# Bidirectional gated attention and convolution block with modulated norms and feed-forward

A Trainium2 kernel in Tile, and a series of changes to it. Each change is traced through the code, then its result is given.

The kernel normalises and modulates 256 context and 512 latent tokens into hT, then runs four attention heads, a 31-tap convolution branch and a feed-forward of eight groups. Every large matmul uses a high and a low F32R part of each operand, and `mm3` adds three products in PSUM, whose eight banks are shared by tags "b" and "a" with four slots each. Statistics of convolution tiles are queued as `lnstat` closures that `pump` traces later, and modulation columns are built one per `mod()` call in modc. Head outputs, convolution tiles and early gates go through DRAM tiles hd, cdr and sd between the stages. Tile orders all readers and writers, and a tile waits for a slot of its tag until the earlier tile's accessors are done.

## The inputs

The reference program's inputs, by name, type and shape:

~~~text
x: float32 [1, 512, 1024]
c: float32 [1, 1024]
ctx: float32 [1, 256, 1024]
c_ctx: float32 [1024]
w_mod: float32 [1, 1024, 6144]
b_mod: float32 [1, 6144]
norm1_g: float32 [1, 1024]
w_in: float32 [1, 1024, 12304]
mlstm_gate_b: float32 [1, 16]
qk_conv_w: float32 [1, 5, 4096]
conv_dw_w: float32 [1, 31, 1024]
conv_ln_g: float32 [1, 1024]
conv_ln_b: float32 [1, 1024]
w_conv_out: float32 [1, 1024, 1024]
mlstm_norm_g: float32 [1, 2048]
w_mlstm_out: float32 [1, 2048, 1024]
w_out: float32 [1, 1024, 1024]
norm2_g: float32 [1, 1024]
w_ff1: float32 [1, 1024, 4096]
w_ff2: float32 [1, 4096, 1024]
final_g: float32 [1024]
~~~

## The kernel

This version passes the check below. Parts that the changes do not touch are left out, as marked.

~~~python
from collections import deque
from contextlib import ExitStack
import concourse.bass as bass
from concourse import mybir
from concourse._compat import with_exitstack
from concourse.masks import make_identity
F32 = mybir.dt.float32
F32R = mybir.dt.float32r
AF = mybir.ActivationFunctionType
ALU = mybir.AluOpType
P = 128
D = 1024
KT = D // P
T = 512
C = 256
TOK = C + T
NT = T // P
H = 4
HD = 512
FF = 4096
NFF = FF // P
NS = 6
NX = 3
NE = 3
NWM = 4
LOWP = 800
EPS = 1e-6
NEG = -1e30
KS = HD ** -0.5
O_BM = 0
O_G1 = O_BM + 48
O_G2 = O_G1 + KT
O_LG = O_G2 + KT
O_LB = O_LG + KT
O_MG = O_LB + KT
O_GB = O_MG + 16
O_QK = O_GB + 1
O_DW = O_QK + 32 * 5
NCOL = O_DW + KT * 31
@with_exitstack
def block(ctx, tc, a, out):
    nc = tc.nc
    mm = nc.tensor.matmul
    cst = ctx.enter_context(tc.tile_pool(name="cst", bufs=1))
    wp = ctx.enter_context(tc.tile_pool(name="wp", bufs=4))
    hp = ctx.enter_context(tc.tile_pool(name="hp", bufs=8))
    dr = ctx.enter_context(tc.tile_pool(name="dr", bufs=1, space=bass.MemoryType.DRAM))
    col = cst.tile([P, NCOL], F32, name="col")
    ident = cst.tile([P, P], F32, name="ident")
    make_identity(nc, ident)
    ones = cst.tile([P, P], F32, name="ones")
    nc.gpsimd.memset(ones, 1.0)
    nhalf = cst.tile([P, 8], F32, name="nhalf")
    nc.gpsimd.memset(nhalf, -0.5)
    epsc = cst.tile([P, 1], F32, name="epsc")
    nc.gpsimd.memset(epsc, EPS)
    modc = cst.tile([P, 6, KT], F32, name="modc")
    affc = cst.tile([P, KT], F32, name="affc")
    zm = cst.tile([P, 8, 64], F32, name="zm")
    lns = [cst.tile([P, T], F32, name=f"lns{i}") for i in range(2)]
    def ccol(o, n=1):
        return col[:, o:o + n]
    def rstd_(dst, ms, n):
        nc.gpsimd.tensor_scalar(out=dst, in0=ms, scalar1=1.0, scalar2=EPS, op0=ALU.mult, op1=ALU.add)
        nc.gpsimd.tensor_tensor(out=dst, in0=dst, in1=nhalf[:, :n], op=ALU.pow)
    def rstd2(sq):
        nc.gpsimd.tensor_scalar(out=sq[:, 2:3], in0=sq[:, 0:1], scalar1=sq[:, 1:2], scalar2=EPS, op0=ALU.add, op1=ALU.add)
        nc.gpsimd.tensor_tensor(out=sq[:, 3:4], in0=sq[:, 2:3], in1=nhalf[:, :1], op=ALU.pow)
    def wraw(nm="wraw"):
        return wp.tile([P, D], F32, tag="wraw", name=nm, bufs=3)
    wlast = [None]
    mlast = [None]
    def wpiece(src, shape, scale=None, pin=lambda e, f: f()):
        k, n = shape
        raw = wraw()
        hi = wp.tile([P, D], F32R, tag="whi", name="whi")
        lo = wp.tile([P, D], F32R, tag="wlo", name="wlo")
        s = slice(0, k * n)
        nc.sync.dma_start(out=raw[:, s], in_=src)
        if scale is not None:
            nc.vector.tensor_tensor(out=raw, in0=raw, in1=scale, op=ALU.mult)
        pin("act", lambda: nc.scalar.copy(out=hi[:, s], in_=raw[:, s]))
        wlast[0] = pin("dve", lambda: nc.vector.tensor_tensor(out=lo[:, s], in0=raw[:, s], in1=hi[:, s].bitcast(F32),
                                                              op=ALU.subtract))
        return (hi[:, s].rearrange("p (k n) -> p k n", k=k), lo[:, s].rearrange("p (k n) -> p k n", k=k))
    def mm3(dst, l, r, start, stop):
        mm(dst, lhsT=l[0], rhs=r[0], start=start, stop=False)
        mm(dst, lhsT=l[0], rhs=r[1], start=False, stop=False)
        mlast[0] = mm(dst, lhsT=l[1], rhs=r[0], start=False, stop=stop)
    def split(hi, lo, src):
        nc.scalar.copy(out=hi, in_=src)
        return nc.vector.tensor_tensor(out=lo, in0=src, in1=hi.bitcast(F32), op=ALU.subtract)
    hT = [hp.tile([P, 2, TOK], F32R, tag="h", name=f"hT{k}") for k in range(KT)]
    def hsl(k, lo_, n):
        return hT[k][:, 0, lo_:lo_ + n], hT[k][:, 1, lo_:lo_ + n]
    def projT(dst, w, base, width):
        o = 0
        while o < width:
            n = min(512, width - o)
            for k in range(KT):
                mm3(dst[:, o:o + n], (w[0][:, k, :], w[1][:, k, :]), hsl(k, base + o, n), k == 0, k == KT - 1)
            o += n
    def projN(dsts, w, kp, base):
        for t, dst in enumerate(dsts):
            for kk in range(2):
                k = 2 * kp + kk
                mm3(dst, hsl(k, base + t * P, P), (w[0][:, kk, :], w[1][:, kk, :]), k == 0, k == KT - 1)
    cdr = dr.tile([KT, P, T], F32, name="cdr")
    hd = dr.tile([16, P, T], F32, name="hd")
    Hd = dr.tile([64, TOK], F32, name="Hd")
    sd = dr.tile([NS + NX + NE, P, T], F32, name="sd")
    queue = deque()
    def pump(n):
        while n > 0 and queue:
            queue.popleft()()
            n -= 1
    with ExitStack() as hs:
        hq2 = hs.enter_context(tc.tile_pool(name="hq2", bufs=2))
        hqa = hs.enter_context(tc.tile_pool(name="hqa", bufs=1))
        hq = hs.enter_context(tc.tile_pool(name="hq", bufs=1))
        p0s = ExitStack()
        p0 = p0s.enter_context(tc.tile_pool(name="p0", bufs=1))
        p0b = p0s.enter_context(tc.tile_pool(name="p0b", bufs=2))
        ps = ctx.enter_context(tc.tile_pool(name="ps", bufs=4, space=bass.MemoryType.PSUM))
        def bank(nm):
            return ps.tile([P, 512], F32, tag="b", name=nm, bufs=4)
        def bank_a(nm):
            return ps.tile([P, 512], F32, tag="a", name=nm, bufs=4)
        def crow(src, nm):
            r_ = p0.tile([P, D], F32, name=nm)
            nc.sync.dma_start(out=r_[0:1, :], in_=src)
            for n in range(2):
                nn = slice(n * 512, (n + 1) * 512)
                pc = bank("pcr")
                mm(pc, lhsT=ones[0:1, :], rhs=r_[0:1, nn], start=True, stop=True)
                slu = nc.scalar.activation(out=r_[:, nn], in_=pc, func=AF.Silu)
            return r_, slu
        pins = {}
        def pin(e, f):
            if e in pins:
                with tc.issue_after(pins[e].ins):
                    pins[e] = f()
            else:
                pins[e] = f()
            return pins[e]
        cL, pins["act"] = crow(a["c"][0:1, :], "cL")
        ssq = p0.tile([P, 6], F32, name="ssq")
        rs = p0.tile([P, 6], F32, name="rs")
        def xload(t):
            xt = p0.tile([P, D], F32, name=f"xt{t}")
            src = a["ctx"][t * P:(t + 1) * P, :] if t < 2 else a["x"][(t - 2) * P:(t - 1) * P, :]
            nc.sync.dma_start(out=xt, in_=src)
            return xt
        def xstat(t, xt, dve=False):
            junk = p0.tile([P, D], F32, tag=f"jnk{int(dve)}", name="junk")
            acc = ssq[:, t:t + 1]
            if dve:
                pin("dve", lambda: nc.vector.scalar_tensor_tensor(out=junk, in0=xt, scalar=1.0 / D, in1=xt, op0=ALU.mult,
                                                                  op1=ALU.mult, accum_out=acc))
            else:
                pin("act", lambda: nc.scalar.activation(out=junk, in_=xt, func=AF.Square, scale=1.0 / 32.0, accum_out=acc))
            rstd_(rs[:, t:t + 1], ssq[:, t:t + 1], 1)
        def xscale(t, xt, n):
            return nc.vector.tensor_scalar(out=xt[:, :n], in0=xt[:, :n], scalar1=rs[:, t:t + 1], scalar2=None,
                                           op0=ALU.mult)
        m1 = p0.tile([P, 2, KT, 2], F32, name="m1")
        def modload(j, parts=(1, 0)):
            r = {}
            for s in parts:
                raw = p0.tile([P, D], F32, tag="wm", name="wm", bufs=NWM)
                nc.sync.dma_start(out=raw, in_=a["wmt"][s, j])
                r[s] = raw
            return r
        def moddot1(j, c, cv, raw, s):
            return nc.vector.scalar_tensor_tensor(out=raw, in0=raw, scalar=1.0, in1=cv, op0=ALU.mult, op1=ALU.mult,
                                                  accum_out=m1[:, c, j, s:s + 1])
        def moddot(j, c, cv, raws=None):
            raws = raws or modload(j)
            for s in (1, 0):
                moddot1(j, c, cv, raws[s], s)
            modaff(j, c)
        def modaff(j, c):
            for s in (1, 0):
                nc.vector.tensor_scalar(out=m1[:, c, j, s:s + 1], in0=m1[:, c, j, s:s + 1],
                                        scalar1=ccol(O_BM + s * KT + j), scalar2=None, op0=ALU.add)
            return nc.vector.tensor_scalar(out=m1[:, c, j, 1:2], in0=m1[:, c, j, 1:2], scalar1=1.0,
                                           scalar2=ccol(O_G1 + j), op0=ALU.add, op1=ALU.mult)
        def hmake(j, c, pt, tl, o, p=lambda e, f: f()):
            n = len(tl) * P
            for i, xt in enumerate(tl):
                p("pe", lambda: nc.tensor.transpose(pt[:, i * P:(i + 1) * P], xt[:, j * P:(j + 1) * P], ident))
            hf = p0b.tile([P, T], F32, tag="hf", name="hf")
            hi, lo = hT[j][:, 0, o:o + n], hT[j][:, 1, o:o + n]
            p("act", lambda: nc.scalar.activation(out=hf[:, :n], in_=pt[:, :n], func=AF.Identity,
                                                  scale=m1[:, c, j, 1:2], bias=m1[:, c, j, 0:1]))
            p("act", lambda: nc.scalar.copy(out=hi, in_=hf[:, :n]))
            p("dve", lambda: nc.vector.tensor_tensor(out=lo, in0=hf[:, :n], in1=hi.bitcast(F32), op=ALU.subtract))
# ... lines 198 to 210 left out
        def products(j, w, rng):
            for i in rng:
                mm3(sacc[i], (w[0][:, i, :], w[1][:, i, :]), hsl(j, C, T), j == 0, j == KT - 1)
            pins["pe"] = mlast[0]
        def xrest(t):
            x_ = xl[t][:, 3 * P:]
            pin("act", lambda: nc.scalar.activation(out=x_, in_=x_, func=AF.Copy, scale=rs[:, t + 2:t + 3]))
        wn = wpiece(a["was"][0], (NS, P), pin=pin)
        hmake(0, 0, bank("pt"), xl, C, pin)
        for j in range(KT):
            w = wn
            if j < KT - 1:
                wn = wpiece(a["was"][j + 1], (NS, P), pin=off if j else pin)
                moddot(j + 1, 0, cL)
            if j == 0:
# ... lines 226 to 228 left out
            if j < KT - 1:
                hmake(j + 1, 0, bank("pt"), xl, C, (lambda e, f: pin(e, f) if e == "pe" else f()) if j else pin)
            if j == 0:
                xrest(2)
# ... lines 233 to 235 left out
        for t in range(2):
            junk = p0.tile([P, D], F32, tag="jnk0", name="junk")
            nc.scalar.activation(out=junk, in_=xc[t], func=AF.Square, scale=1.0 / 32.0, accum_out=ssq[:, t:t + 1])
            rstd_(rs[:, t:t + 1], ssq[:, t:t + 1], 1)
            xscale(t, xc[t], D)
        cC, _ = crow(a["cc"][0:1, :], "cC")
        for i in range(NS):
            so = p0b.tile([P, T], F32, tag="hf", name="so")
            nc.scalar.activation(out=so, in_=sacc[i], func=AF.Sigmoid)
            nc.sync.dma_start(out=sd[i], in_=so)
        side = deque()
        def tick():
            if side:
                side.popleft()()
        def ctxpart(j):
            moddot(j, 1, cC)
            hmake(j, 1, bank("ptc"), xc, 0)
        for j in range(KT):
            side.append(lambda j=j: ctxpart(j))
        pools = {}
        def gates():
            with tc.tile_pool(name="p1", bufs=1) as p1:
                w = wpiece(a["wg"], (KT, P))
                Gc, Gl = bank_a("Gc"), bank_a("Gl")
                projT(Gc, w, 0, C)
                projT(Gl, w, C, T)
                msk = p1.tile([64, TOK], F32, name="msk")
                nc.sync.dma_start(out=msk, in_=a["msk"])
                one64 = p1.tile([64, TOK], F32, name="one64")
                nc.gpsimd.memset(one64, 1.0)
                Gs = p1.tile([P, TOK], F32, name="Gs")
                for r in range(4):
                    R = slice(32 * r, 32 * r + 32)
# ... lines 269 to 272 left out
                zi = p1.tile([64, TOK], F32, name="zi")
                nc.scalar.copy(out=zi, in_=Gs[64:128, :])
                zf = Gs[0:64, :]
                L = p1.tile([64, TOK], F32, name="L")
# ... lines 277 to 280 left out
                LM = p1.tile([64, TOK], F32, name="LM")
                nc.vector.tensor_tensor(out=LM, in0=L, in1=msk, op=ALU.mult)
                Fr = p1.tile([64, TOK], F32, name="Fr")
                Qp = p1.tile([64, TOK + 2], F32, name="Qp")
                Mx = p1.tile([64, TOK], F32, name="Mx")
# ... lines 286 to 292 left out
                Hs = p1.tile([64, TOK], F32, name="Hs")
                Z = p1.tile([64, 2, T], F32, name="Z")
# ... lines 295 to 299 left out
                def finish():
                    pz = bank("pz")
                    for i in range(8):
                        nc.tensor.transpose(pz[:, i * 64:(i + 1) * 64], Z[:, i // 4, (i % 4) * P:(i % 4 + 1) * P],
                                            ident[0:64, 0:64])
                    nc.scalar.copy(out=zm.rearrange("p a b -> p (a b)"), in_=pz)
                return finish, p1
        def qk_tile(h, i, which, hi, lo):
            f = (16 if which == "k" else 0) + 4 * h + i
            w = wpiece(a["wqk"][f], (KT, P))
            raw = hq2.tile([P, 774], F32, tag="craw", name="craw")
            acc = hq2.tile([P, 770], F32, tag="cacc", name="cacc")
# ... lines 312 to 337 left out
        def glu_steps(j):
            up = hq2.tile([P, 8, 94], F32, tag="up", name="up")
            u = up[:, :, 15:79]
            def step(s):
                w = wpiece(a["wglu"][s, j], (KT, P))
                pg = bank("pg")
                projT(pg, w, C, T)
                pv = pg.rearrange("p (r c) -> p r c", r=8)
                if s:
                    nc.gpsimd.memset(up[:, :, 0:15], 0.0)
                    nc.gpsimd.memset(up[:, :, 79:94], 0.0)
                    nc.scalar.activation(out=u, in_=pv, func=AF.Sigmoid)
                else:
                    nc.vector.tensor_tensor(out=u, in0=pv, in1=u, op=ALU.mult)
                    conv31(j, up)
                tick()
            return [lambda: step(1), lambda: step(0)]
        def glu_tile(j):
            for st in glu_steps(j):
                st()
        def conv31(j, up):
            acc = hqa.tile([P, T], F32, tag="ca", name="ca", bufs=2)
            accv = acc.rearrange("p (r c) -> p r c", r=8)
            def tap(d):
                w_ = ccol(O_DW + 31 * j + d)
                if d == 0:
                    nc.scalar.activation(out=accv, in_=up[:, :, 0:64], func=AF.Copy, scale=w_)
                else:
                    nc.vector.scalar_tensor_tensor(out=accv, in0=up[:, :, d:d + 64], scalar=w_, in1=accv,
                                                   op0=ALU.mult, op1=ALU.add)
            with tc.high_priority(offset=-LOWP):
                for d in range(31):
                    tap(d)
            queue.append(lambda: lnstat(j, acc, up.rearrange("p r c -> p (r c)")[:, :T]))
        ln = {"m0": hqa.tile([P, T], F32, name="lnm0"), "s1": lns[0], "s2": lns[1]}
        def lnstat(j, acc, sq):
            if j == 0:
                pm0 = bank("pm0")
                mm(pm0, lhsT=ones, rhs=acc, start=True, stop=True)
                nc.scalar.activation(out=ln["m0"], in_=pm0, func=AF.Copy, scale=1.0 / P)
            nc.vector.tensor_tensor(out=acc, in0=acc, in1=ln["m0"], op=ALU.subtract)
            nc.sync.dma_start(out=cdr[j], in_=acc)
            if j == 0:
                nc.scalar.copy(out=ln["s1"], in_=acc)
                nc.scalar.activation(out=ln["s2"], in_=acc, func=AF.Square)
            else:
                nc.scalar.activation(out=sq, in_=acc, func=AF.Square)
                nc.vector.tensor_tensor(out=ln["s1"], in0=ln["s1"], in1=acc, op=ALU.add)
                nc.vector.tensor_tensor(out=ln["s2"], in0=ln["s2"], in1=sq, op=ALU.add)
        def lnfinish():
            mu, rv = ln["s1"], ln["s2"]
            p1_, p2_ = bank("ps1"), bank("ps2")
            mm(p1_, lhsT=ones, rhs=ln["s1"], start=True, stop=True)
            mm(p2_, lhsT=ones, rhs=ln["s2"], start=True, stop=True)
            nc.scalar.activation(out=mu, in_=p1_, func=AF.Copy, scale=1.0 / D)
            sq = hq2.tile([P, T], F32, tag="cacc", name="sq")
            nc.scalar.activation(out=sq, in_=mu, func=AF.Square)
            nc.vector.scalar_tensor_tensor(out=rv, in0=p2_, scalar=1.0 / D, in1=sq, op0=ALU.mult, op1=ALU.subtract)
            nc.vector.tensor_scalar(out=rv, in0=rv, scalar1=0.0, scalar2=None, op0=ALU.max)
            nc.scalar.activation(out=rv, in_=rv, func=AF.Sqrt, bias=epsc)
            nc.vector.reciprocal(out=rv, in_=rv)
        def ab_early(i):
            w = wpiece(a["wab"][i - NS], (KT, P))
            pg = bank("pab")
            projT(pg, w, C, T)
            so = hq2.tile([P, T], F32, tag="cacc", name="so")
            nc.scalar.activation(out=so, in_=pg, func=AF.Sigmoid)
            nc.sync.dma_start(out=sd[i], in_=so)
            tick()
        def k_proj(h):
            khi = pools["kv"].tile([P, 4, TOK], F32R, tag="kvh", name="khi")
            klo = pools["kv"].tile([P, 4, TOK], F32R, tag="kvl", name="klo")
            for i in range(4):
                qk_tile(h, i, "k", khi, klo)
            return khi, klo
        def q_proj(h):
            qhi = hq.tile([P, 4, T], F32R, tag="qh", name="qhi")
            qlo = hq.tile([P, 4, T], F32R, tag="ql", name="qlo")
            for i in range(4):
                qk_tile(h, i, "q", qhi, qlo)
            return qhi, qlo
        def p5_steps(h):
            sg = hq.tile([P, NT, HD], F32, tag="sg", name="sg")
            acc = []
            def step(kp):
                if kp == 0:
                    acc.extend(bank("p5") for _ in range(NT))
                projN(acc, wpiece(a["wp5"][h, kp], (2, HD)), kp, C)
                if kp == 3:
                    for t in range(NT):
                        nc.scalar.copy(out=sg[:, t, :], in_=acc[t])
            return sg, deque([lambda kp=kp: step(kp) for kp in range(4)])
        def attend(h, he, he2, khi, klo, qhi, qlo, more, mid):
            sg, p5 = p5_steps(h)
            def scores(t):
                sp = bank_a("spc"), bank_a("spl")
                tt = slice(t * P, (t + 1) * P)
                for x_, (o, n) in enumerate(((0, C), (C, T))):
                    for i in range(4):
                        mm3(sp[x_][:, :n], (qhi[:, i, tt], qlo[:, i, tt]),
                            (khi[:, i, o:o + n], klo[:, i, o:o + n]), i == 0, i == 3)
                return sp
# ... lines 440 to 443 left out
            for t in range(NT):
# ... lines 445 to 454 left out
                den = he2.tile([P, 4], F32, tag="den", name="den")
                E = []
                for d in range(2):
                    r = 32 * d + 4 * t + h
                    e = pools["E"].tile([P, TOK], F32, tag=f"E{d}", name=f"E{d}")
# ... lines 460 to 475 left out
                dn = he2.tile([P, 2], F32, tag="dn", name="dn")
# ... lines 477 to 481 left out
                pm_ = he.tile([P, TOK], F32, tag="pm_", name="pm_")
                nc.vector.tensor_scalar(out=pm_[:, :dg + P], in0=E[0][:, :dg + P], scalar1=dn[:, 0:1],
                                        scalar2=None, op0=ALU.mult)
                for o, n in ((0, C), (dg, P)):
                    nc.vector.scalar_tensor_tensor(out=pm_[:, o:o + n], in0=E[1][:, o:o + n], scalar=dn[:, 1:2],
                                                   in1=pm_[:, o:o + n], op0=ALU.mult, op1=ALU.add)
                if t < NT - 1:
                    nc.vector.tensor_scalar(out=pm_[:, dg + P:], in0=E[1][:, dg + P:], scalar1=dn[:, 1:2],
                                            scalar2=None, op0=ALU.mult)
                if t < 2:
                    pth = he.tile([P, 6, P], F32R, tag=f"pth{t}", name="pth")
                    ptl = he.tile([P, 6, P], F32R, tag=f"ptl{t}", name="ptl")
                else:
                    if t == 2:
                        pth2 = hq.tile([P, 2, 6, P], F32R, tag="qh", name="pth2")
                        ptl2 = hq.tile([P, 2, 6, P], F32R, tag="ql", name="ptl2")
                    pth, ptl = pth2[:, t - 2], ptl2[:, t - 2]
                for hf in range(2):
                    tp = bank("tp")
                    for j in range(3):
                        jj = 3 * hf + j
                        nc.tensor.transpose(tp[:, j * P:(j + 1) * P], pm_[:, jj * P:(jj + 1) * P], ident)
                    js = slice(3 * hf, 3 * hf + 3)
                    split(pth[:, js, :], ptl[:, js, :], tp[:, :384].rearrange("p (j t) -> p j t", j=3))
                Ps.append((pth, ptl))
            pump(9)
            nc.scalar.activation(out=sg, in_=sg, func=AF.Sigmoid)
            vhi = pools["kv"].tile([P, 6, HD], F32R, tag="kvh", name="vhi")
            vlo = pools["kv"].tile([P, 6, HD], F32R, tag="kvl", name="vlo")
            pv = [(bank_a if j < 2 else bank)("pv") for j in range(6)]
            for kp in range(4):
                projN(pv, wpiece(a["wv"][h, kp], (2, HD)), kp, 0)
            for j in range(6):
                split(vhi[:, j, :], vlo[:, j, :], pv[j])
            def store(t, hm):
                st = he.tile([P, HD], F32, tag="st", name="st")
                nc.vector.transpose(out=st, in_=hm)
                for i in range(4):
                    nc.sync.dma_start(
                        out=hd[4 * h:4 * h + 4, :, t * P + 32 * i:t * P + 32 * i + 32].rearrange(
                            "k (b r) c -> r (k b) c", r=32),
                        in_=st[32 * i:32 * i + 32, :].rearrange("r (b c) -> r b c", c=32))
            for t in range(NT):
                po = bank("po")
                for j in range(6):
                    mm3(po, (Ps[t][0][:, j, :], Ps[t][1][:, j, :]), (vhi[:, j, :], vlo[:, j, :]), j == 0, j == 5)
                hm = he2.tile([P, HD], F32, tag="hm", name="hm")
                sq = he2.tile([P, 2], F32, tag="sq", name="sq")
                nc.scalar.activation(out=hm, in_=po, func=AF.Square, scale=HD ** -0.5, accum_out=sq[:, 0:1])
                rstd_(sq[:, 1:2], sq[:, 0:1], 1)
                nc.vector.scalar_tensor_tensor(out=hm, in0=po, scalar=sq[:, 1:2], in1=sg[:, t, :],
                                               op0=ALU.mult, op1=ALU.mult)
                store(t, hm)
                if mid and t == 1:
                    mid()
            pump(9)
        glu_tile(0)
        for i in range(NS, NS + NX):
            ab_early(i)
        qh = q_proj(0)
        while side:
            tick()
        p0s.close()
        pools["kv"] = hs.enter_context(tc.tile_pool(name="kvp", bufs=1))
        fin, _ = gates()
        kh = k_proj(0)
        fin()
        he = hs.enter_context(tc.tile_pool(name="he", bufs=1))
        he2 = hs.enter_context(tc.tile_pool(name="he2", bufs=2))
        pools["E"] = hs.enter_context(tc.tile_pool(name="heE", bufs=2))
        def lnend():
            pump(9)
            lnfinish()
        for h in range(H):
            if h:
                kh = k_proj(h)
                if h == H - 1:
                    glu_tile(7)
                qh = q_proj(h)
            if h < H - 1:
                attend(h, he, he2, *kh, *qh, lambda: glu_steps(2 * h + 1), None)
            else:
                attend(h, he, he2, *kh, *qh,
                              lambda: [lambda i=i: ab_early(i) for i in range(NS + NX, NS + NX + NE)], lnend)
            if h < H - 1:
                glu_tile(2 * h + 2)
    with ExitStack() as fs:
        ma = fs.enter_context(tc.tile_pool(name="ma", bufs=1))
        mp = fs.enter_context(tc.tile_pool(name="mp", bufs=16))
        m1p = fs.enter_context(tc.tile_pool(name="m1p", bufs=1))
        m2p = fs.enter_context(tc.tile_pool(name="m2p", bufs=3))
        m3p = fs.enter_context(tc.tile_pool(name="m3p", bufs=1))
        def big(shape, dt, nm):
            return ma.tile(shape, dt, tag="big", name=nm)
        def m4(shape, dt, nm):
            return mp.tile(shape, dt, tag="m", name=nm, bufs=8)
        def s2(nm, dt=F32):
            return mp.tile([P, T], dt, tag="s", name=nm, bufs=16)
        def h6(shape, dt, nm):
            return hp.tile(shape, dt, tag="h", name=nm)
        def t2(nm, n=T):
            return m2p.tile([P, n], F32, tag="t2", name=nm)
        cvb = big([P, KT, T], F32, "cv")
        cv = [cvb[:, j, :] for j in range(KT)]
        for j in range(KT):
            nc.sync.dma_start(out=cv[j], in_=cdr[j])
        cB = m3p.tile([P, D], F32, tag="r1", name="cB")
        nc.sync.dma_start(out=cB, in_=a["c"][0:1, :].to_broadcast([P, D]))
        nc.scalar.activation(out=cB, in_=cB, func=AF.Silu)
        mods = deque((ch, j) for ch in (2, 3, 4, 5) for j in range(KT))
        mraw = deque()
        def modfetch():
            if mods:
                ch, j = mods.popleft()
                raw = wp.tile([P, D], F32, tag="wm", name="wmt", bufs=2)
                nc.gpsimd.dma_start(out=raw, in_=a["wmt"][ch, j])
                mraw.append((ch, j, raw))
        def mod(after=None):
            if not mraw:
                return
            ch, j, raw = mraw.popleft()
            with tc.issue_after((after or wlast[0]).ins):
                nc.vector.scalar_tensor_tensor(out=raw, in0=raw, scalar=1.0, in1=cB, op0=ALU.mult, op1=ALU.mult,
                                               accum_out=modc[:, ch, j:j + 1])
            if j == KT - 1:
                nc.vector.tensor_tensor(out=modc[:, ch, :], in0=modc[:, ch, :], in1=ccol(O_BM + ch * KT, KT),
                                        op=ALU.add)
            modfetch()
        modfetch()
        modfetch()
        for j in range(KT):
            nc.vector.tensor_tensor(out=cv[j], in0=cv[j], in1=lns[0], op=ALU.subtract)
            nc.vector.tensor_tensor(out=cv[j], in0=cv[j], in1=lns[1], op=ALU.mult)
            lsilu = nc.scalar.activation(out=cv[j], in_=cv[j], func=AF.Silu, scale=ccol(O_LG + j), bias=ccol(O_LB + j))
        sig = [s2(f"sig{i}") for i in range(16)]
        for i in range(NS + NX + NE):
            nc.sync.dma_start(out=sig[i], in_=sd[i])
        def ab_tile(i):
            w = wpiece(a["wab"][i - NS], (KT, P))
            pg = bank("pab")
            projT(pg, w, C, T)
            with tc.issue_after(lsilu.ins):
                nc.scalar.activation(out=sig[i], in_=pg, func=AF.Sigmoid)
        for i in range(NS + NX + NE, 16):
            ab_tile(i)
            mod()
        act = []
        for j in range(KT):
            aj = m4([P, 2, T], F32R, "act")
            split(aj[:, 0, :], aj[:, 1, :], cv[j])
            act.append(aj)
        hm_ = []
        def hmload(k):
            if k == 0:
                hb = big([P, KT, 2, T], F32R, "hmT")
                hm_.extend(hb[:, i, :, :] for i in range(KT))
            if k >= KT:
                hm_.append(h6([P, 2, T], F32R, "hmT"))
            raw = t2("hraw")
            nc.sync.dma_start(out=raw, in_=hd[k])
            nc.scalar.activation(out=hm_[k][:, 0, :], in_=raw, func=AF.Copy, scale=ccol(O_MG + k))
            nc.vector.scalar_tensor_tensor(out=hm_[k][:, 1, :], in0=raw, scalar=ccol(O_MG + k),
                                           in1=hm_[k][:, 0, :].bitcast(F32), op0=ALU.mult, op1=ALU.subtract)
        for k in range(16):
            queue.append(lambda k=k: hmload(k))
        def row(src, r_, after=None):
            pr = bank("pr")
            with tc.issue_after((after or mlast[0]).ins):
                nc.tensor.transpose(pr[0:KT, 0:P], src, ident)
            t_ = t2("rowt", P)
            nc.scalar.copy(out=t_[0:KT, :], in_=pr[0:KT, 0:P])
            rd = dr.tile([KT, P], F32, name="rowd")
            nc.sync.dma_start(out=rd, in_=t_[0:KT, :])
            nc.sync.dma_start(out=r_, in_=rd.rearrange("j p -> (j p)")[None, :].to_broadcast([P, D]))
            return r_
# ... lines 657 to 664 left out
        ga1 = row(modc[:, 2, :], m1p.tile([P, D], F32, tag="r2", name="ga1"))
        yT = []
        ws = []
        for j in range(KT):
            pc = bank("pym")
            for s in range(2):
# ... lines 671 to 674 left out
                if s == 0:
                    mod()
            if j == KT - 1:
                ws = [wpiece(a["wo"][k], (1, D), ga1) for k in range(2)]
            y_ = sig[KT + j]
            nc.vector.tensor_tensor(out=y_, in0=pc, in1=y_, op=ALU.mult)
            nc.vector.tensor_tensor(out=y_, in0=y_, in1=sig[j], op=ALU.add)
            yt = m4([P, 2, T], F32R, "yT")
            split(yt[:, 0, :], yt[:, 1, :], y_)
            yT.append(yt)
            mod()
            if j == 6:
                nc.vector.tensor_scalar(out=affc, in0=modc[:, 4, :], scalar1=1.0, scalar2=None, op0=ALU.add)
                nc.vector.tensor_tensor(out=affc, in0=affc, in1=ccol(O_G2, KT), op=ALU.mult)
        x1 = []
        for t in range(NT):
            x_ = h6([P, D], F32, "x1")
            nc.sync.dma_start(out=x_, in_=a["x"][t * P:(t + 1) * P, :])
            x1.append(x_)
        aff2 = row(affc, h6([P, D], F32, "aff2"))
        sh2 = row(modc[:, 3, :], h6([P, D], F32, "sh2"))
        po = [(bank_a if i < 4 else bank)("pwo") for i in range(8)]
        NP1 = 5
        for k in range(KT):
            if k >= 2:
                ws.append(wpiece(a["wo"][k], (1, D), ga1))
            w = ws[k]
            if k < NP1:
                for t in range(NT):
                    tt = slice(t * P, (t + 1) * P)
                    for n in range(2):
                        nn = slice(n * 512, (n + 1) * 512)
                        mm3(po[2 * t + n], (yT[k][:, 0, tt], yT[k][:, 1, tt]), (w[0][:, 0, nn], w[1][:, 0, nn]),
                            k == 0, False)
        def w1first(i):
            raw = wraw()
            nc.sync.dma_start(out=raw, in_=a["w1"][i])
            hl = [[], []]
            for n in range(2):
                nn = slice(n * 512, (n + 1) * 512)
                hi, lo = s2("w1h", F32R), s2("w1l", F32R)
                split(hi, lo, raw[:, nn])
                for p_, x_ in ((0, hi), (1, lo)):
                    hl[p_] += [x_[:, k * P:(k + 1) * P] for k in range(4)]
            return hl
        w1 = [w1first(i) for i in range(4)]
        h2T = big([P, 2, KT, T], F32R, "h2T")
        sqs = [m2p.tile([P, 4], F32, name=f"ss{t}", bufs=1) for t in range(NT)]
        xhs = {}
        tlast = [None]
        def last_part(t):
            tt = slice(t * P, (t + 1) * P)
            for n in range(2):
                nn = slice(n * 512, (n + 1) * 512)
                for k in range(NP1, KT):
                    w = ws[k]
                    mm3(po[2 * t + n], (yT[k][:, 0, tt], yT[k][:, 1, tt]), (w[0][:, 0, nn], w[1][:, 0, nn]),
                        False, k == KT - 1)
                nc.vector.tensor_tensor(out=x1[t][:, nn], in0=po[2 * t + n], in1=x1[t][:, nn], op=ALU.add)
                nc.scalar.activation(out=po[2 * t + n], in_=x1[t][:, nn], func=AF.Square, scale=1.0 / 32.0,
                                     accum_out=sqs[t][:, n:n + 1])
            rstd2(sqs[t])
            return mlast[0]
        def scaled(t, hf):
            hh = slice(hf * 512, (hf + 1) * 512)
            xh = xhs[t, hf] = t2("xh")
            nc.vector.scalar_tensor_tensor(out=xh, in0=x1[t][:, hh], scalar=sqs[t][:, 3:4], in1=aff2[:, hh],
                                           op0=ALU.mult, op1=ALU.mult)
            nc.vector.tensor_tensor(out=xh, in0=xh, in1=sh2[:, hh], op=ALU.add)
        def turned(t, after):
            tt = slice(t * P, (t + 1) * P)
            for hf in range(2):
                pt = bank_a("pt2")
                with tc.issue_after(after.ins):
                    for k in range(4):
                        nc.tensor.transpose(pt[:, k * P:(k + 1) * P], xhs[t, hf][:, k * P:(k + 1) * P], ident)
                ptv = pt.rearrange("p (k t) -> p k t", k=4)
                kk = slice(4 * hf, 4 * hf + 4)
                tlast[0] = split(h2T[:, 0, kk, tt], h2T[:, 1, kk, tt], ptv)
        last_part(0)
        scaled(0, 0)
        scaled(0, 1)
        last_part(1)
        scaled(1, 0)
        turned(0, last_part(2))
        scaled(1, 1)
        l3 = last_part(3)
        scaled(2, 0)
        turned(1, l3)
        def rest(after):
            scaled(2, 1)
            scaled(3, 0)
            turned(2, after)
            scaled(3, 1)
            turned(3, after)
        NG = 8
        fg = m3p.tile([P, D], F32, tag="r1", name="fg")
        nc.sync.dma_start(out=fg, in_=a["fg"][0:1, :].to_broadcast([P, D]))
        def w1load(g):
            r = []
            for i in range(4):
                w = wpiece(a["w1"][4 * g + i], (KT, P))
                r.append([[w[p_][:, k, :] for k in range(KT)] for p_ in range(2)])
                mod(tlast[0])
            return r
        def ff1(g, ws):
            r = []
            pfs = []
            if g == 0:
                pfs = [bank("pf") for _ in range(4)]
            for o, n in ((0, 256), (256, 256)) if g == 0 else ():
                if o:
                    rest(mlast[0])
                for i in range(4):
                    for k in range(KT):
                        mm3(pfs[i][:, o:o + n], (ws[i][0][k], ws[i][1][k]),
                            (h2T[:, 0, k, o:o + n], h2T[:, 1, k, o:o + n]), k == 0, k == KT - 1)
            for i in range(4):
                w = ws[i]
                if g == 0:
                    pf = pfs[i]
                else:
                    pf = bank("pf")
                    for k in range(KT):
                        mm3(pf, (w[0][k], w[1][k]), (h2T[:, 0, k, :], h2T[:, 1, k, :]), k == 0, k == KT - 1)
                rl = t2("rl")
                nc.scalar.activation(out=rl, in_=pf, func=AF.Relu)
                nc.scalar.activation(out=rl, in_=rl, func=AF.Square)
                ft = h6([P, 2, T], F32R, "fT") if g % 2 == 0 else m4([P, 2, T], F32R, "fT")
                split(ft[:, 0, :], ft[:, 1, :], rl)
                r.append(ft)
            return r
        def w2load(g):
            r = []
            for i in range(4):
                raw = wraw("w2raw")
                nc.sync.dma_start(out=raw, in_=a["w2"][4 * g + i])
                nc.vector.tensor_tensor(out=raw, in0=raw, in1=ga2, op=ALU.mult)
                hi = m4([P, D], F32R, "w2h")
                nc.scalar.copy(out=hi, in_=raw)
                lo = []
                for n in range(2):
                    nn = slice(n * 512, (n + 1) * 512)
                    l_ = s2("w2l", F32R)
                    nc.vector.tensor_tensor(out=l_, in0=raw[:, nn], in1=hi[:, nn].bitcast(F32), op=ALU.subtract)
                    lo.append(l_)
                r.append((hi, lo))
            return r
        def ff2(g, ft, w2):
            for t in range(NT):
                tt = slice(t * P, (t + 1) * P)
                if g == NG - 1:
                    sq = m2p.tile([P, 4], F32, tag="ss", name="ss")
                for n in range(2):
                    nn = slice(n * 512, (n + 1) * 512)
                    pf = bank("pf2")
                    for i in range(4):
                        mm3(pf, (ft[i][:, 0, tt], ft[i][:, 1, tt]), (w2[i][0][:, nn], w2[i][1][n]), i == 0, i == 3)
                    nc.vector.tensor_tensor(out=x1[t][:, nn], in0=pf, in1=x1[t][:, nn], op=ALU.add)
                    if g == NG - 1:
                        xh = t2("xh")
                        nc.scalar.activation(out=xh, in_=x1[t][:, nn], func=AF.Square, scale=1.0 / 32.0,
                                             accum_out=sq[:, n:n + 1])
                        nc.vector.tensor_tensor(out=x1[t][:, nn], in0=x1[t][:, nn], in1=fg[:, nn], op=ALU.mult)
                if g == NG - 1:
                    rstd2(sq)
                    for n in range(2):
                        nn = slice(n * 512, (n + 1) * 512)
                        if n:
                            nc.vector.tensor_scalar(out=x1[t][:, nn], in0=x1[t][:, nn], scalar1=sq[:, 3:4],
                                                    scalar2=None, op0=ALU.mult)
                        else:
                            nc.scalar.activation(out=x1[t][:, nn], in_=x1[t][:, nn], func=AF.Copy, scale=sq[:, 3:4])
                        nc.sync.dma_start(out=out[t * P:(t + 1) * P, nn], in_=x1[t][:, nn])
        prev = None
        for g in range(NG):
            ft = ff1(g, w1)
            m_ = mlast[0]
            if g + 1 < NG:
                w1 = w1load(g + 1)
            if g == 0:
                ga2 = row(modc[:, 5, :], m1p.tile([P, D], F32, tag="r2", name="ga2"), m_)
            if prev is not None:
                ff2(*prev)
            w2 = w2load(g)
            prev = (g, ft, w2)
        ff2(*prev)
def _layout(np, i):
    x = np.ascontiguousarray
    f = {k: np.asarray(v) for k, v in i.items()}
    w_in = f["w_in"][0]
    d = {"x": x(f["x"][0]), "ctx": x(f["ctx"][0]), "c": x(f["c"]), "fg": x(f["final_g"][None, :])}
    def cols(v, n=P):
        return v.reshape(-1, n).T
    def tiles(w, n):
        k, m = w.shape
        return x(w.reshape(k // P, P, m // n, n).transpose(2, 1, 0, 3))
# ... lines 872 to 888 left out
    def nat(w):
        return x(w.reshape(4, 2, P, H, HD).transpose(3, 0, 2, 1, 4).reshape(H, 4, P, -1))
# ... lines 891 to 910 left out
def build(shapes):
    import concourse.bacc as bacc
    import concourse.tile as tile
    nc = bacc.Bacc("TRN2", target_bir_lowering=False, num_devices=1, dynamic_dma_scratch_size=4096)
    aps = {k: nc.dram_tensor(f"in_{k}", s, F32, kind="ExternalInput").ap() for k, s in shapes.items()}
    out = nc.dram_tensor("out_0_dram", (T, D), F32, kind="ExternalOutput").ap()
    with tile.TileContext(nc) as tc:
        block(tc, aps, out)
    return nc
def kernel(**inputs):
    import numpy as np
    from concourse.bass_utils import run_bass_kernel_spmd
    d = _layout(np, inputs)
    nc = build({k: v.shape for k, v in d.items()})
    r = run_bass_kernel_spmd(nc, [{f"in_{k}": v for k, v in d.items()}], core_ids=[0])
    return np.asarray(r.results[0]["out_0_dram"]).reshape(1, T, D)
~~~

## The check

Each version is built for the chip and then run in the instruction-level simulator with its race detector on. The run must end, and the outputs must be finite and agree with the reference within bounds. A version can fail by a data race (a PSUM bank conflict among them), a semaphore race, a deadlock, NaN or inf, wrong values, a read of memory that it has not written, or a refusal by the build. The simulator fills memory that was never written with NaN and refuses most reads of bytes that still belong to an earlier tile. Tile gives a tile its slot at its first write; tiles of one tag take their slots in the order in which the code first writes them, while other ready work may be reordered; a deadlock over slots is found when the kernel is built.

## Change 1, to the kernel above

This one passes the check and is taken as given; some later changes start from it.

~~~diff
--- before.py
+++ after.py
@@ -514,13 +514,22 @@
             for j in range(6):
                 split(vhi[:, j, :], vlo[:, j, :], pv[j])
             def store(t, hm):
-                st = he.tile([P, HD], F32, tag="st", name="st")
+                st = he2.tile([P, HD], F32, tag="st", name="st")
+                if h == H - 1:
+                    th = bank_a("th")
+                    for i in range(4):
+                        nc.tensor.transpose(th[:, i * P:(i + 1) * P], hm[:, i * P:(i + 1) * P], ident)
+                    nc.scalar.copy(out=st, in_=th)
+                    nc.sync.dma_start(out=hd[4 * h:4 * h + 4, :, t * P:(t + 1) * P].rearrange("i p t -> p i t"),
+                                      in_=st.rearrange("p (i t) -> p i t", i=4))
+                    return
                 nc.vector.transpose(out=st, in_=hm)
                 for i in range(4):
                     nc.sync.dma_start(
                         out=hd[4 * h:4 * h + 4, :, t * P + 32 * i:t * P + 32 * i + 32].rearrange(
                             "k (b r) c -> r (k b) c", r=32),
                         in_=st[32 * i:32 * i + 32, :].rearrange("r (b c) -> r b c", c=32))
+            pend = None
             for t in range(NT):
                 po = bank("po")
                 for j in range(6):
~~~

## Change 2, to the kernel above

~~~diff
--- before.py
+++ after.py
@@ -373,7 +373,8 @@
         def lnstat(j, acc, sq):
             if j == 0:
                 pm0 = bank("pm0")
-                mm(pm0, lhsT=ones, rhs=acc, start=True, stop=True)
+                with tc.issue_after(mlast[0].ins):
+                    mm(pm0, lhsT=ones, rhs=acc, start=True, stop=True)
                 nc.scalar.activation(out=ln["m0"], in_=pm0, func=AF.Copy, scale=1.0 / P)
             nc.vector.tensor_tensor(out=acc, in0=acc, in1=ln["m0"], op=ALU.subtract)
             nc.sync.dma_start(out=cdr[j], in_=acc)
@@ -504,7 +505,7 @@
                     js = slice(3 * hf, 3 * hf + 3)
                     split(pth[:, js, :], ptl[:, js, :], tp[:, :384].rearrange("p (j t) -> p j t", j=3))
                 Ps.append((pth, ptl))
-            pump(9)
+            pump(9 if h else 0)
             nc.scalar.activation(out=sg, in_=sg, func=AF.Sigmoid)
             vhi = pools["kv"].tile([P, 6, HD], F32R, tag="kvh", name="vhi")
             vlo = pools["kv"].tile([P, 6, HD], F32R, tag="kvl", name="vlo")
@@ -722,7 +723,7 @@
         sqs = [m2p.tile([P, 4], F32, name=f"ss{t}", bufs=1) for t in range(NT)]
         xhs = {}
         tlast = [None]
-        def last_part(t):
+        def last_part(t, between=None):
             tt = slice(t * P, (t + 1) * P)
             for n in range(2):
                 nn = slice(n * 512, (n + 1) * 512)
@@ -733,6 +734,8 @@
                 nc.vector.tensor_tensor(out=x1[t][:, nn], in0=po[2 * t + n], in1=x1[t][:, nn], op=ALU.add)
                 nc.scalar.activation(out=po[2 * t + n], in_=x1[t][:, nn], func=AF.Square, scale=1.0 / 32.0,
                                      accum_out=sqs[t][:, n:n + 1])
+                if n == 0 and between:
+                    between()
             rstd2(sqs[t])
             return mlast[0]
         def scaled(t, hf):
~~~

The change skips the mid-attend pump for head 0, ties the pm0 matmul behind mlast[0], and gives last_part an optional between callback that no caller passes. Two things are to be checked: whether the postponed lnstat calls release the up and ca slots before later glu steps need them, and whether the edge from mlast[0] to the pm0 matmul leaves an order that can be scheduled.

`glu_tile(0)` queues lnstat(0), and the glu steps inside attend of head 0 queue lnstat(1). Tags "up" and "ca" have two slots each, and lnstat is the last user of its pair (for j == 0 of its ca tile alone, since that branch does not use sq). `pump(9 if h else 0)` takes nothing in head 0, so both entries stay until the closing `pump(9)` of the same attend, which takes both. The third pair belongs to `glu_tile(2)`, traced after attend returns. At most two pairs are live and two slots exist. Heads 1 to 3 still take nine at both pumps.

The pm0 matmul exists only for j == 0, so it is traced once, at that closing pump. mlast[0] is then the last `mm3` into po for t == 3. That matmul reads Ps, vhi and vlo, none of which lnstat produces, so the edge runs from an earlier PE instruction to a later one and closes no circle. The po banks before pm0 have their Square and `scalar_tensor_tensor` readers traced already, so tag "b" can give pm0 a slot.

Every call of `last_part` leaves `between` at None, so its new branch never fires.

Verdict: it passes the check.

Result: the version passed the check.

## Change 3, on top of change 1

~~~diff
--- before.py
+++ after.py
@@ -20,8 +20,8 @@
 FF = 4096
 NFF = FF // P
 NS = 6
-NX = 3
-NE = 3
+NX = 5
+NE = 2
 NWM = 4
 LOWP = 800
 EPS = 1e-6
@@ -238,7 +238,9 @@
             nc.scalar.activation(out=junk, in_=xc[t], func=AF.Square, scale=1.0 / 32.0, accum_out=ssq[:, t:t + 1])
             rstd_(rs[:, t:t + 1], ssq[:, t:t + 1], 1)
             xscale(t, xc[t], D)
-        cC, _ = crow(a["cc"][0:1, :], "cC")
+        cC = p0.tile([P, D], F32, name="cC")
+        nc.sync.dma_start(out=cC, in_=a["cc"][0:1, :].to_broadcast([P, D]))
+        nc.scalar.activation(out=cC, in_=cC, func=AF.Silu)
         for i in range(NS):
             so = p0b.tile([P, T], F32, tag="hf", name="so")
             nc.scalar.activation(out=so, in_=sacc[i], func=AF.Sigmoid)
@@ -540,11 +542,16 @@
                 rstd_(sq[:, 1:2], sq[:, 0:1], 1)
                 nc.vector.scalar_tensor_tensor(out=hm, in0=po, scalar=sq[:, 1:2], in1=sg[:, t, :],
                                                op0=ALU.mult, op1=ALU.mult)
-                store(t, hm)
+                if h < H - 1:
+                    store(t, hm)
+                elif pend:
+                    store(*pend)
+                pend = (t, hm)
                 if mid and t == 1:
                     mid()
             pump(9)
-        glu_tile(0)
+            if h == H - 1:
+                store(*pend)
         for i in range(NS, NS + NX):
             ab_early(i)
         qh = q_proj(0)
@@ -561,19 +568,20 @@
         def lnend():
             pump(9)
             lnfinish()
+        glus = iter(range(KT))
         for h in range(H):
             if h:
                 kh = k_proj(h)
-                if h == H - 1:
-                    glu_tile(7)
+                if h == 1 or h == H - 1:
+                    glu_tile(next(glus))
                 qh = q_proj(h)
             if h < H - 1:
-                attend(h, he, he2, *kh, *qh, lambda: glu_steps(2 * h + 1), None)
+                attend(h, he, he2, *kh, *qh, lambda: glu_steps(next(glus)), None)
             else:
                 attend(h, he, he2, *kh, *qh,
                               lambda: [lambda i=i: ab_early(i) for i in range(NS + NX, NS + NX + NE)], lnend)
             if h < H - 1:
-                glu_tile(2 * h + 2)
+                glu_tile(next(glus))
     with ExitStack() as fs:
         ma = fs.enter_context(tc.tile_pool(name="ma", bufs=1))
         mp = fs.enter_context(tc.tile_pool(name="mp", bufs=16))
@@ -634,6 +642,7 @@
         for i in range(NS + NX + NE, 16):
             ab_tile(i)
             mod()
+        mod()
         act = []
         for j in range(KT):
             aj = m4([P, 2, T], F32R, "act")
@@ -703,7 +712,7 @@
         aff2 = row(affc, h6([P, D], F32, "aff2"))
         sh2 = row(modc[:, 3, :], h6([P, D], F32, "sh2"))
         po = [(bank_a if i < 4 else bank)("pwo") for i in range(8)]
-        NP1 = 5
+        NP1 = 4
         for k in range(KT):
             if k >= 2:
                 ws.append(wpiece(a["wo"][k], (1, D), ga1))
@@ -731,7 +740,7 @@
         sqs = [m2p.tile([P, 4], F32, name=f"ss{t}", bufs=1) for t in range(NT)]
         xhs = {}
         tlast = [None]
-        def last_part(t):
+        def last_part(t, between=None):
             tt = slice(t * P, (t + 1) * P)
             for n in range(2):
                 nn = slice(n * 512, (n + 1) * 512)
@@ -742,6 +751,8 @@
                 nc.vector.tensor_tensor(out=x1[t][:, nn], in0=po[2 * t + n], in1=x1[t][:, nn], op=ALU.add)
                 nc.scalar.activation(out=po[2 * t + n], in_=x1[t][:, nn], func=AF.Square, scale=1.0 / 32.0,
                                      accum_out=sqs[t][:, n:n + 1])
+                if n == 0 and between:
+                    between()
             rstd2(sqs[t])
             return mlast[0]
         def scaled(t, hf):
@@ -767,15 +778,16 @@
         scaled(1, 0)
         turned(0, last_part(2))
         scaled(1, 1)
-        l3 = last_part(3)
+        last_part(3, lambda: turned(1, mlast[0]))
         scaled(2, 0)
-        turned(1, l3)
-        def rest(after):
-            scaled(2, 1)
-            scaled(3, 0)
-            turned(2, after)
-            scaled(3, 1)
-            turned(3, after)
+        scaled(2, 1)
+        def rest(i):
+            if i == 1:
+                scaled(3, 0)
+                turned(2, mlast[0])
+            elif i == 2:
+                scaled(3, 1)
+                turned(3, mlast[0])
         NG = 8
         fg = m3p.tile([P, D], F32, tag="r1", name="fg")
         nc.sync.dma_start(out=fg, in_=a["fg"][0:1, :].to_broadcast([P, D]))
@@ -841,20 +853,25 @@
                         mm3(pf, (ft[i][:, 0, tt], ft[i][:, 1, tt]), (w2[i][0][:, nn], w2[i][1][n]), i == 0, i == 3)
                     nc.vector.tensor_tensor(out=x1[t][:, nn], in0=pf, in1=x1[t][:, nn], op=ALU.add)
                     if g == NG - 1:
-                        xh = t2("xh")
-                        nc.scalar.activation(out=xh, in_=x1[t][:, nn], func=AF.Square, scale=1.0 / 32.0,
+                        if n == 0:
+                            xo = h6([P, D], F32, "xo")
+                        nc.vector.tensor_tensor(out=xo[:, nn], in0=x1[t][:, nn], in1=fg[:, nn], op=ALU.mult)
+                        nc.scalar.activation(out=pf, in_=x1[t][:, nn], func=AF.Square, scale=1.0 / 32.0,
                                              accum_out=sq[:, n:n + 1])
-                        nc.vector.tensor_tensor(out=x1[t][:, nn], in0=x1[t][:, nn], in1=fg[:, nn], op=ALU.mult)
+                        if n == 0:
+                            nc.vector.tensor_scalar(out=sq[:, 2:3], in0=sq[:, 0:1], scalar1=EPS, scalar2=None,
+                                                    op0=ALU.add)
                 if g == NG - 1:
-                    rstd2(sq)
+                    nc.scalar.activation(out=sq[:, 3:4], in_=sq[:, 1:2], func=AF.Sqrt, bias=sq[:, 2:3])
+                    nc.vector.reciprocal(out=sq[:, 3:4], in_=sq[:, 3:4])
                     for n in range(2):
                         nn = slice(n * 512, (n + 1) * 512)
                         if n:
-                            nc.vector.tensor_scalar(out=x1[t][:, nn], in0=x1[t][:, nn], scalar1=sq[:, 3:4],
+                            nc.scalar.activation(out=xo[:, nn], in_=xo[:, nn], func=AF.Copy, scale=sq[:, 3:4])
+                        else:
+                            nc.vector.tensor_scalar(out=xo[:, nn], in0=xo[:, nn], scalar1=sq[:, 3:4],
                                                     scalar2=None, op0=ALU.mult)
-                        else:
-                            nc.scalar.activation(out=x1[t][:, nn], in_=x1[t][:, nn], func=AF.Copy, scale=sq[:, 3:4])
-                        nc.sync.dma_start(out=out[t * P:(t + 1) * P, nn], in_=x1[t][:, nn])
+                        (nc.scalar if n else nc.sync).dma_start(out=out[t * P:(t + 1) * P, nn], in_=xo[:, nn])
         prev = None
         for g in range(NG):
             ft = ff1(g, w1)
~~~

The change moves glu tiles and gate projections, delays the last head's stores, reworks rest and the final normalisation, and sets NP1 to 4. Two things are to be checked: whether the call of rest in ff1 leads to turned(2) and turned(3) before h2T columns 256 to 511 are read, and whether lnstat frees up and ca slots in time for the glus order.

The diff redefines `rest(i)` to act only on `i == 1` and `i == 2`, but ff1 keeps `if o:` followed by `rest(mlast[0])`. It is called once, with the value that `mm` returned. A matmul object equals neither 1 nor 2, so the body does nothing: `scaled(3, 0)`, `turned(2, mlast[0])`, `scaled(3, 1)` and `turned(3, mlast[0])` are never traced. Only turned(0) and turned(1) write h2T, in columns 0 to 255.

For the glus order, tiles 1 and 2 hold both up and ca slots when attend of head 1 takes tile 3. lnstat(1) uses only its own acc and up, ln and cdr, nothing of tile 3, so it is ready work that can go ahead and release a pair.

The second pass of ff1 then reads `h2T[:, 0, k, o:o + n]` with o = 256. h2T is a "big" tile in pool ma with one slot, held before it by hmT of equal size, 32 KiB per partition. Columns 256 to 511 still hold hmT's bytes, so this matmul reads bytes of the earlier tile; a chip would multiply stale data.

Verdict: it reads memory that it has not written, or goes out of bounds.

Result: the version read memory that it had not written, or went out of bounds.

~~~text
RuntimeError: Attempt to read data for sbuf tensor h2T_7999 (id: 887) accessed memory that's potentially conflicting with
  - hmT_6865 (line 592, id: 707)
~~~

## Change 4, on top of change 1

~~~diff
--- before.py
+++ after.py
@@ -540,11 +540,16 @@
                 rstd_(sq[:, 1:2], sq[:, 0:1], 1)
                 nc.vector.scalar_tensor_tensor(out=hm, in0=po, scalar=sq[:, 1:2], in1=sg[:, t, :],
                                                op0=ALU.mult, op1=ALU.mult)
-                store(t, hm)
+                if h < H - 1:
+                    store(t, hm)
+                elif pend:
+                    store(*pend)
+                pend = (t, hm)
                 if mid and t == 1:
                     mid()
-            pump(9)
-        glu_tile(0)
+            pump(9 if h else 0)
+            if h == H - 1:
+                store(*pend)
         for i in range(NS, NS + NX):
             ab_early(i)
         qh = q_proj(0)
@@ -561,19 +566,21 @@
         def lnend():
             pump(9)
             lnfinish()
+        glus = iter(range(KT))
         for h in range(H):
             if h:
                 kh = k_proj(h)
-                if h == H - 1:
-                    glu_tile(7)
+                pump(9)
+                if h == 1 or h == H - 1:
+                    glu_tile(next(glus))
                 qh = q_proj(h)
             if h < H - 1:
-                attend(h, he, he2, *kh, *qh, lambda: glu_steps(2 * h + 1), None)
+                attend(h, he, he2, *kh, *qh, lambda: glu_steps(next(glus)), None)
             else:
                 attend(h, he, he2, *kh, *qh,
                               lambda: [lambda i=i: ab_early(i) for i in range(NS + NX, NS + NX + NE)], lnend)
             if h < H - 1:
-                glu_tile(2 * h + 2)
+                glu_tile(next(glus))
     with ExitStack() as fs:
         ma = fs.enter_context(tc.tile_pool(name="ma", bufs=1))
         mp = fs.enter_context(tc.tile_pool(name="mp", bufs=16))
@@ -634,6 +641,7 @@
         for i in range(NS + NX + NE, 16):
             ab_tile(i)
             mod()
+        mod()
         act = []
         for j in range(KT):
             aj = m4([P, 2, T], F32R, "act")
@@ -703,7 +711,7 @@
         aff2 = row(affc, h6([P, D], F32, "aff2"))
         sh2 = row(modc[:, 3, :], h6([P, D], F32, "sh2"))
         po = [(bank_a if i < 4 else bank)("pwo") for i in range(8)]
-        NP1 = 5
+        NP1 = 4
         for k in range(KT):
             if k >= 2:
                 ws.append(wpiece(a["wo"][k], (1, D), ga1))
@@ -731,7 +739,7 @@
         sqs = [m2p.tile([P, 4], F32, name=f"ss{t}", bufs=1) for t in range(NT)]
         xhs = {}
         tlast = [None]
-        def last_part(t):
+        def last_part(t, between=None):
             tt = slice(t * P, (t + 1) * P)
             for n in range(2):
                 nn = slice(n * 512, (n + 1) * 512)
@@ -742,6 +750,8 @@
                 nc.vector.tensor_tensor(out=x1[t][:, nn], in0=po[2 * t + n], in1=x1[t][:, nn], op=ALU.add)
                 nc.scalar.activation(out=po[2 * t + n], in_=x1[t][:, nn], func=AF.Square, scale=1.0 / 32.0,
                                      accum_out=sqs[t][:, n:n + 1])
+                if n == 0 and between:
+                    between()
             rstd2(sqs[t])
             return mlast[0]
         def scaled(t, hf):
~~~

The change delays the last head's stores by one step, draws glu tiles from an iterator with moved pumps, adds one mod() call and lowers NP1 to 4. Two things are to be checked: whether each queued lnstat is traced before a later glu tile needs its up and ca slots, and whether the four whi and wlo slots hold every ws piece that last_part reads.

`next(glus)` gives tile 0 to attend of head 0, 1 to the `glu_tile` after it, 2 after `k_proj(1)`, 3 to attend 1, 4 after it, 5 to attend 2, 6 after it and 7 after `k_proj(3)`. With two up and two ca slots, tile j takes slots that are free at the latest after lnstat(j - 2), so it is enough that this lnstat is traced first. The first pump of attend 0 takes lnstat(0) and `pump(9)` after `k_proj(1)` takes lnstat(1), covering tiles 2 and 3. The pumps of attend 1 cover 4 and 5, `pump(9)` after `k_proj(2)` covers 6, and those of attend 2 cover 7.

With NP1 = 4 the loop itself consumes ws[0] to ws[3], and `range(NP1, KT)` in last_part reads ws[4] to ws[7]. whi and wlo have four slots, which these four pieces take over. `w1first` uses wraw and s2, and the next `wpiece` comes in w1load, after every last_part.

store(t - 1) is traced right after hm of step t, so two hm slots suffice, and `store(*pend)` sends step 3. The added `mod()` completes columns one call earlier and returns when mraw is empty.

Verdict: it passes the check.

Result: the version passed the check.

## Change 5, on top of change 4

~~~diff
--- before.py
+++ after.py
@@ -20,8 +20,8 @@
 FF = 4096
 NFF = FF // P
 NS = 6
-NX = 3
-NE = 3
+NX = 5
+NE = 2
 NWM = 4
 LOWP = 800
 EPS = 1e-6
@@ -238,7 +238,9 @@
             nc.scalar.activation(out=junk, in_=xc[t], func=AF.Square, scale=1.0 / 32.0, accum_out=ssq[:, t:t + 1])
             rstd_(rs[:, t:t + 1], ssq[:, t:t + 1], 1)
             xscale(t, xc[t], D)
-        cC, _ = crow(a["cc"][0:1, :], "cC")
+        cC = p0.tile([P, D], F32, name="cC")
+        nc.sync.dma_start(out=cC, in_=a["cc"][0:1, :].to_broadcast([P, D]))
+        nc.scalar.activation(out=cC, in_=cC, func=AF.Silu)
         for i in range(NS):
             so = p0b.tile([P, T], F32, tag="hf", name="so")
             nc.scalar.activation(out=so, in_=sacc[i], func=AF.Sigmoid)
@@ -373,7 +375,8 @@
         def lnstat(j, acc, sq):
             if j == 0:
                 pm0 = bank("pm0")
-                mm(pm0, lhsT=ones, rhs=acc, start=True, stop=True)
+                with tc.issue_after(mlast[0].ins):
+                    mm(pm0, lhsT=ones, rhs=acc, start=True, stop=True)
                 nc.scalar.activation(out=ln["m0"], in_=pm0, func=AF.Copy, scale=1.0 / P)
             nc.vector.tensor_tensor(out=acc, in0=acc, in1=ln["m0"], op=ALU.subtract)
             nc.sync.dma_start(out=cdr[j], in_=acc)
@@ -504,7 +507,7 @@
                     js = slice(3 * hf, 3 * hf + 3)
                     split(pth[:, js, :], ptl[:, js, :], tp[:, :384].rearrange("p (j t) -> p j t", j=3))
                 Ps.append((pth, ptl))
-            pump(9)
+            pump(9 if h else 0)
             nc.scalar.activation(out=sg, in_=sg, func=AF.Sigmoid)
             vhi = pools["kv"].tile([P, 6, HD], F32R, tag="kvh", name="vhi")
             vlo = pools["kv"].tile([P, 6, HD], F32R, tag="kvl", name="vlo")
@@ -777,15 +780,16 @@
         scaled(1, 0)
         turned(0, last_part(2))
         scaled(1, 1)
-        l3 = last_part(3)
+        last_part(3, lambda: turned(1, mlast[0]))
         scaled(2, 0)
-        turned(1, l3)
-        def rest(after):
-            scaled(2, 1)
-            scaled(3, 0)
-            turned(2, after)
-            scaled(3, 1)
-            turned(3, after)
+        scaled(2, 1)
+        def rest(i):
+            if i == 1:
+                scaled(3, 0)
+                turned(2, mlast[0])
+            elif i == 2:
+                scaled(3, 1)
+                turned(3, mlast[0])
         NG = 8
         fg = m3p.tile([P, D], F32, tag="r1", name="fg")
         nc.sync.dma_start(out=fg, in_=a["fg"][0:1, :].to_broadcast([P, D]))
@@ -802,12 +806,12 @@
             if g == 0:
                 pfs = [bank("pf") for _ in range(4)]
             for o, n in ((0, 256), (256, 256)) if g == 0 else ():
-                if o:
-                    rest(mlast[0])
                 for i in range(4):
                     for k in range(KT):
                         mm3(pfs[i][:, o:o + n], (ws[i][0][k], ws[i][1][k]),
                             (h2T[:, 0, k, o:o + n], h2T[:, 1, k, o:o + n]), k == 0, k == KT - 1)
+                    if not o:
+                        rest(i)
             for i in range(4):
                 w = ws[i]
                 if g == 0:
@@ -851,20 +855,25 @@
                         mm3(pf, (ft[i][:, 0, tt], ft[i][:, 1, tt]), (w2[i][0][:, nn], w2[i][1][n]), i == 0, i == 3)
                     nc.vector.tensor_tensor(out=x1[t][:, nn], in0=pf, in1=x1[t][:, nn], op=ALU.add)
                     if g == NG - 1:
-                        xh = t2("xh")
-                        nc.scalar.activation(out=xh, in_=x1[t][:, nn], func=AF.Square, scale=1.0 / 32.0,
+                        if n == 0:
+                            xo = h6([P, D], F32, "xo")
+                        nc.vector.tensor_tensor(out=xo[:, nn], in0=x1[t][:, nn], in1=fg[:, nn], op=ALU.mult)
+                        nc.scalar.activation(out=pf, in_=x1[t][:, nn], func=AF.Square, scale=1.0 / 32.0,
                                              accum_out=sq[:, n:n + 1])
-                        nc.vector.tensor_tensor(out=x1[t][:, nn], in0=x1[t][:, nn], in1=fg[:, nn], op=ALU.mult)
+                        if n == 0:
+                            nc.vector.tensor_scalar(out=sq[:, 2:3], in0=sq[:, 0:1], scalar1=EPS, scalar2=None,
+                                                    op0=ALU.add)
                 if g == NG - 1:
-                    rstd2(sq)
+                    nc.scalar.activation(out=sq[:, 3:4], in_=sq[:, 1:2], func=AF.Sqrt, bias=sq[:, 2:3])
+                    nc.vector.reciprocal(out=sq[:, 3:4], in_=sq[:, 3:4])
                     for n in range(2):
                         nn = slice(n * 512, (n + 1) * 512)
                         if n:
-                            nc.vector.tensor_scalar(out=x1[t][:, nn], in0=x1[t][:, nn], scalar1=sq[:, 3:4],
+                            nc.scalar.activation(out=xo[:, nn], in_=xo[:, nn], func=AF.Copy, scale=sq[:, 3:4])
+                        else:
+                            nc.vector.tensor_scalar(out=xo[:, nn], in0=xo[:, nn], scalar1=sq[:, 3:4],
                                                     scalar2=None, op0=ALU.mult)
-                        else:
-                            nc.scalar.activation(out=x1[t][:, nn], in_=x1[t][:, nn], func=AF.Copy, scale=sq[:, 3:4])
-                        nc.sync.dma_start(out=out[t * P:(t + 1) * P, nn], in_=x1[t][:, nn])
+                        (nc.scalar if n else nc.sync).dma_start(out=out[t * P:(t + 1) * P, nn], in_=xo[:, nn])
         prev = None
         for g in range(NG):
             ft = ff1(g, w1)
~~~

The change shifts the NX and NE split, broadcasts cC by DMA, defers head 0's lnstat, interleaves rest(i) into ff1 and writes the output through xo. Two things are to be checked: whether lnstat releases the up and ca slots before a third glu tile needs them, and whether turned fills h2T columns 256 to 511 before the second pass of ff1 reads them.

Both pumps of head 0 now take nothing, so lnstat(0) and lnstat(1) stay queued while tiles 0 and 1 hold the two ca slots and tile 1 an up slot. `pump(9)` after `k_proj(1)` takes both, and tile 2 is traced after it. From head 1 on, both pumps in attend take nine. The pm0 edge starts at a matmul already traced, which needs nothing from lnstat.

last_part(3) traces turned(1) after its first half, so h2T columns 0 to 255 precede ff1. In the first pass `rest(i)` follows each i: i == 1 traces turned(2), columns 256 to 383, and i == 2 traces turned(3), columns 384 to 511. The pass with o = 256 comes after both. Of three t2 slots, xh (2,0), (2,1) and (3,0) fill all; turned(2) frees two before `scaled(3, 1)`.

Three `ab_tile` calls plus the kept `mod()` make four calls, equal to the kernel's four there, so the modc columns are complete at their reads. The four xo tiles take the "h" slots of group 6's fT, already read by ff2.

Verdict: it passes the check.

Result: the version passed the check.
